# A change to a kernel

A Trainium2 kernel in raw Bass. Each change is traced through the code before it is run; then its result is given, and at the end why.

## The inputs

From the reference program:

~~~python
D_MODEL = 1024
BATCH = 1
SEQ = 1024
DEPTH = 2
DEC_BATCH = 8
DEC_SEQ = 16
PAST_LEN = 256
CHUNK = 64
QBLOCK = 128
RMS_EPS = 1e-6
NEG_BIG = -1e30
RWKV_HEADS = 8
RWKV_HEAD_DIM = 64
RWKV_WIDTH = RWKV_HEADS * RWKV_HEAD_DIM
DECAY_LORA = 64
AAA_LORA = 64
RWKV_SHIFT_WIDTH = 3 * RWKV_WIDTH + DECAY_LORA + AAA_LORA
GN_EPS = 64e-5
MLA_HEADS = 8
MLA_NOPE = 64
MLA_ROPE = 32
MLA_V = 64
MLA_Q_LORA = 384
MLA_KV_LORA = 256
MLA_WIDTH = MLA_HEADS * MLA_V
ROPE_THETA = 10000.0
SB_HEADS = 8
SB_HEAD_DIM = 64
SB_WIDTH = SB_HEADS * SB_HEAD_DIM
N_BRANCH = 3
IN_SIZES = (RWKV_SHIFT_WIDTH, RWKV_WIDTH, MLA_Q_LORA, MLA_KV_LORA, MLA_ROPE, MLA_WIDTH,
            SB_WIDTH, SB_WIDTH, SB_WIDTH, SB_WIDTH, N_BRANCH * D_MODEL)
D_IN = (RWKV_SHIFT_WIDTH + RWKV_WIDTH + MLA_Q_LORA + MLA_KV_LORA + MLA_ROPE + MLA_WIDTH
        + 4 * SB_WIDTH + N_BRANCH * D_MODEL)
RWKV_SIZES = (RWKV_WIDTH, RWKV_WIDTH, RWKV_WIDTH, DECAY_LORA, AAA_LORA)
~~~

The reference program's inputs, by name, type and shape:

~~~text
x_prompt: float32 [1, 1024, 1024]
x_sample: float32 [8, 16, 1024]
state_rwkv_wkv: float32 [2, 8, 8, 64, 64]
state_rwkv_shift: float32 [2, 8, 1, 1664]
cache_mla_ckv: float32 [2, 8, 256, 256]
cache_mla_krope: float32 [2, 8, 256, 32]
cache_sb_k: float32 [2, 8, 256, 8, 64]
cache_sb_v: float32 [2, 8, 256, 8, 64]
c_prompt: float32 [1, 1024]
c_sample: float32 [8, 1024]
w_ada: float32 [2, 1024, 3072]
b_ada: float32 [2, 3072]
norm_g: float32 [2, 1024]
w_in: float32 [2, 1024, 8480]
rwkv_mu: float32 [2, 1664]
rwkv_w0: float32 [2, 512]
rwkv_w_up: float32 [2, 64, 512]
rwkv_a0: float32 [2, 512]
rwkv_a_up: float32 [2, 64, 512]
rwkv_k_k: float32 [2, 512]
rwkv_k_a: float32 [2, 512]
rwkv_r_k: float32 [2, 512]
rwkv_gn_g: float32 [2, 512]
rwkv_gn_b: float32 [2, 512]
w_br_rwkv: float32 [2, 512, 1024]
mla_q_norm: float32 [2, 384]
mla_w_uq: float32 [2, 384, 768]
mla_kv_norm: float32 [2, 256]
mla_w_ukv: float32 [2, 256, 1024]
mla_qn_nope: float32 [2, 64]
mla_qn_rope: float32 [2, 32]
mla_kn_nope: float32 [2, 64]
mla_kn_rope: float32 [2, 32]
w_br_mla: float32 [2, 512, 1024]
w_br_sb: float32 [2, 512, 1024]
w_out: float32 [2, 1024, 1024]
~~~

## The kernel

This version passes the check below. Parts that the changes do not touch are left out, as marked.

~~~python
from contextlib import ExitStack, contextmanager
from dataclasses import dataclass
import numpy as np
import concourse.bass as bass
from concourse import mybir
ALU = mybir.AluOpType
ACT = mybir.ActivationFunctionType
AX = mybir.AxisListType
F32 = mybir.dt.float32
P = 128
D = 1024
KD = D // P
L = 2
TP = 1024
NB = 8
TS = 16
PAST = 256
T = TP + NB * TS
NT = T // P
NPT = TP // P
TG = 384
NTG = T // TG
HP = 4
# ... lines 24 to 47 left out
def shape_constants():
# ... lines 49 to 66 left out
    first = np.where(t < TP, t % 64 == 0, (t - TP) % TS == 0)
# ... lines 68 to 82 left out
        self.eng, self.own, self.n = eng, own, {}
    def __call__(self, ins, sem=None):
# ... lines 85 to 88 left out
class Stages:
    def __init__(self, nc):
        self.nc, self.k, self.first = nc, 0, None
    @contextmanager
    def stage(self, *names):
# ... lines 94 to 96 left out
        for n in names:
            sems.append(nc.alloc_semaphore(f"{n}_{self.k}", **({} if self.first is None else {"num": self.first + len(sems)})))
            self.first = sems[0].num
# ... lines 100 to 114 left out
def build(nc, A, O, only=None):
    with ExitStack() as ctx:
        def sbt(name, shape, dt=F32):
            return ctx.enter_context(nc.sbuf_tensor(name, shape, dt))
        S = Stages(nc)
        y_tail = nc.alloc_semaphore("y_tail_stored")
        ps = ctx.enter_context(nc.psum_tensor("banks", [P, 8, 512], F32))
# ... lines 122 to 134 left out
        with S.stage("consts_loaded", "c_loaded", "tanh_done", "silu_done", "cT_ready", "vec") as (block, sb, (consts_loaded, c_loaded, tanh_done, silu_done, cT_ready, vec)):
# ... lines 136 to 142 left out
            def _(act):
                act.wait_ge(c_loaded, 16)
                nc.scalar.activation(th[:, :], c[:, :], ACT.Tanh, scale=0.5).then_inc(tanh_done, 1)
# ... lines 146 to 153 left out
            def _(dve):
                own = InOrder(dve, vec)
                own(nc.vector.memset(cT[:, :, :], 0.0))
                dve.wait_ge(tanh_done, 1)
# ... lines 158 to 161 left out
        for l in range(LAYERS):
# ... lines 163 to 171 left out
            with nc.sbuf_tensor(f"w_gate_ahead_{S.k}", [P, 2, KD, P], F32) as wg0, nc.sbuf_tensor(f"w_gate_sums_ahead_{S.k}", [P, 3, KD // 2, P], F32) as wgs0:
# ... lines 173 to 175 left out
NC = 1 + NB
# ... lines 177 to 186 left out
def modulation(nc, S, A, l, ps, con, gates, x_state, hT, cT, E):
    ident = con("ident")
    V, ACTE, mm = nc.vector, nc.scalar, nc.tensor.matmul
# ... lines 190 to 193 left out
    with S.stage(*names) as (block, sb, (b_loaded, bg_loaded, gates_stored, w0_loaded, w1_loaded, w2_loaded, w3_loaded, x0_loaded, x1_loaded, x2_loaded, lora_loaded, shift_loaded, first_loaded,
# ... lines 195 to 204 left out
        gate = sb("gate", [P, 2, D])
# ... lines 206 to 209 left out
        def _(sp):
# ... lines 211 to 232 left out
            sp.dma_start(gates, gate[:, :, :]).then_inc(gates_stored, 16)
# ... lines 234 to 284 left out
        def _(act):
            own = InOrder(act, act_own)
            for q in range(3):
# ... lines 288 to 292 left out
                for i in range(3 * q, 3 * q + 3):
                    if i >= 2:
                        act.wait_ge(x_turned, i - 1)
                    ACTE.activation(xn[i % 2][:, :], X[:, i, :], ACT.Copy, scale=ss[:, i:i + 1]).then_inc(xn_done, 1)
# ... lines 297 to 300 left out
            def evacuate(n):
                act.wait_ge(projected, n + 1)
                for a, part_s, b in pad_parts(n):
                    src = ps[:, 2 + n, a]
                    if part_s is None:
                        ins = ACTE.activation(pad[:, b], src, ACT.Copy)
                    else:
                        ins = ACTE.activation(seqs(pad[:, b])[:, :, 1:], src.rearrange("p (b t) -> p b t", t=TS), ACT.Copy)
                ins.then_inc(evacuated, 1)
            def row(j):
                act.wait_ge(rows_ready, j + 1)
                ACTE.activation(gate[:, j // 2, 512 * (j % 2):512 * (j % 2) + 512], ps[:, (5, 6, 7, 2)[j], :], ACT.Copy).then_inc(rows_copied, 1)
# ... lines 313 to 322 left out
        def _(dve):
# ... lines 324 to 342 left out
            for q in range(2):
                ins = V.scalar_tensor_tensor(scaleT[:, 4 * q:4 * q + 4, :], turned[:, 2 + q], 1.0, g[:, 4 * q:4 * q + 4].unsqueeze(2).broadcast_to([P, 4, NC]), ALU.add, ALU.mult)
# ... lines 345 to 374 left out
def rwkv(nc, S, A, O, l, ps, con, hT, yg, zg, ahead, E, y_tail):
    with ExitStack() as ctx:
        def keep(name, shape):
            return ctx.enter_context(nc.sbuf_tensor(f"{name}_{S.k}", shape, F32))
        R = RwkvTiles(
# ... lines 380 to 383 left out
            Z=keep("z_solved", [P, NT, P]), kT=E.kT, w=E.w, wl=E.wl, sh=E.sh, S0=keep("sample_states", [P, NB * 64]), lora=E.lora, ends=E.ends, y_tail=y_tail)
# ... lines 385 to 446 left out
def rwkv_solve(nc, S, A, l, ps, con, T_, h, nx, tails):
    ident = con("ident")
    V, mm = nc.vector, nc.tensor.matmul
    RW, BK, vT, WS = T_.RW[h % 2], T_.BK, T_.vT, T_.WS
    TM, SI, SS, Z = T_.TM, T_.SI, T_.SS, T_.Z
    names = ("rows_ready", "rows_copied", "scores_ready", "sc_masked", "masked", "akv_ready", "akv_copied", "power_ready", "power_copied",
             "e_ready", "e_added", "xg_ready", "xg_copied", "q_ready", "q_added", "w_rows", "w_ready", "w_copied", "scores_read", "first_loaded", "vec", "act_own")
    with S.stage(*names) as (block, sb, (rows_ready, rows_copied, scores_ready, sc_masked, masked, akv_ready, akv_copied, power_ready, power_copied,
# ... lines 455 to 458 left out
        ET = [sb(f"inverseT{s}", [P, 2, 64]) for s in range(2)]
        LO = [sb(f"off_diagonal{s}", [P, 2, 64]) for s in range(2)]
        RH = [sb(f"rhs{s}", [P, 2, P]) for s in range(2)]
        XG = [sb(f"x_and_g{s}", [P, 3 * P]) for s in range(2)]
        Q = sb("q", [P, 2, P])
        WP = [sb(f"w_rows{s}", [P, P]) for s in range(2)]
        X = [xg[:, 0:P].rearrange("p (h n) -> p h n", h=2) for xg in XG]
        G = [xg[:, P:3 * P].rearrange("p (h n) -> p h n", h=2) for xg in XG]
# ... lines 467 to 607 left out
        def _(act):
            copy = nc.scalar.activation
            def rows(i):
# ... lines 611 to 616 left out
                copy(TM[:, i, 0:3, :].rearrange("p q n -> p (q n)"), ps[:, 3, P:4 * P], ACT.Copy).then_inc(rows_copied, 1)
# ... lines 618 to 640 left out
            def w(i):
# ... lines 642 to 644 left out
                if i == NPT:
                    copy(WS[:, :], ps[:, 2, 0:P], ACT.Copy).then_inc(w_copied, 1)
                else:
                    copy(RW[:, i, 2:6:3, :], ps[:, 2, 0:P].rearrange("p (s n) -> p s n", s=2), ACT.Copy).then_inc(w_copied, 1)
# ... lines 649 to 659 left out
        def _(dve):
# ... lines 661 to 699 left out
            def inverse(i, k):
# ... lines 701 to 703 left out
                for rc, e in inv_parts(i, k):
                    ins = V.tensor_tensor(ET[i % 2][rc, :, :], ET[i % 2][rc, :, :], by_head(e), ALU.add)
                own(ins, e_added)
            def solved(i, k):
# ... lines 708 to 717 left out
                if k == 7:
                    for rc, q in out_parts(i, k):
                        V.tensor_tensor(by_head(Z[rc, i, :]), g[rc, :, 64:P], by_head(q)[:, :, 64:P], ALU.add)
                    for rc, q in out_parts(i, k):
                        ins = V.tensor_tensor(by_head(WP[i % 2][rc, :]), g[rc, :, 0:64], by_head(q)[:, :, 0:64], ALU.add)
                    own(ins, w_rows)
                else:
                    for rc, q in out_parts(i, k):
                        ins = V.tensor_tensor(Q[rc, :, :], g[rc, :, :], by_head(q), ALU.add)
# ... lines 727 to 746 left out
Y_GROUPS = ((NPT, NT), (0, 3), (3, 6), (6, NPT))
# ... lines 748 to 755 left out
def rwkv_fused(nc, S, A, O, l, ps, con, hT, yg, zg, ahead, R, h, nx):
    ident = con("ident")
    V, ACTE = nc.vector, nc.scalar
# ... lines 759 to 764 left out
    with S.stage(*names) as (block, sb, (w0_loaded, w1_loaded, par_done, fill_ready, free0, free1, summed, exps_done,
# ... lines 766 to 784 left out
        if scan:
            RW, TM, SI, SS, Z = R.RW[h % 2], R.TM, R.SI, R.SS, R.Z
            Y = Z
            ST = sb("state", [P, P])
            S0 = R.S0
            SN = R.S0
            SD = sb("state_decayed", [P, P])
            U = sb("u_rows_sample", [P, P])
            wide = [sb(f"by_sequence{i}", [P, NB, 64]) for i in range(4)]
# ... lines 794 to 849 left out
        def _(pool):
            G = nc.gpsimd
            if not scan:
                G.memset(R.SS[:, :, :], 0.0)
            if scan:
                pool.wait_ge(z_sigmoid, 1)
                G.tensor_tensor(R.zs[h % 2][:, :], R.zs[h % 2][:, :], t[2][:, :], ALU.mult).then_inc(z_gated, 1)
            for n in range(NCK):
                if scan and n + 1 < NCK:
                    pool.wait_ge(s_scaled, n + 3)
                    G.tensor_tensor(SD[:, :], ST[:, :], R.pend[h % 2][:, n + 1:n + 2].broadcast_to([P, P]), ALU.mult).then_inc(sd_made, 1)
# ... lines 861 to 960 left out
        def _(act):
            own = InOrder(act, act_own)
            def evacuate(n):
# ... lines 964 to 975 left out
                elif kind == "z":
                    ACTE.activation(R.zs[nx % 2][:, c], src, ACT.Copy).then_inc(free[n % 2], 1)
                elif kind == "bs":
                    if g == 0:
                        act.wait_ge(r_done, 1)
                    ACTE.activation(rT[:, c], src, ACT.Copy).then_inc(free[n % 2], 1)
                else:
# ... lines 983 to 995 left out
                    ACTE.activation(raw_of[kind][:, c], src, ACT.Copy).then_inc(free[n % 2], 1)
# ... lines 997 to 999 left out
            for n in range(-1, NCK + 1):
# ... lines 1001 to 1028 left out
                if scan and n % 2 == 1 and 0 <= n < NCK:
# ... lines 1030 to 1033 left out
                    ACTE.activation(Y[64:P, i, :], ps[64:P, ub + 1, 0:P], ACT.Copy).then_inc(y_copied, 1)
# ... lines 1035 to 1041 left out
        def _(dve):
# ... lines 1043 to 1050 left out
            def group(q):
                first, end = Y_GROUPS[q]
# ... lines 1053 to 1065 left out
            def gate(q, bank, at=0):
# ... lines 1067 to 1102 left out
            for n in range(NCK + 1):
                if n == 0:
                    latent_gates(-1)
                if scan and n < NCK:
# ... lines 1107 to 1113 left out
                    for hh in range(2):
                        hc = slice(64 * hh, 64 * hh + 64)
                        ins = V.scalar_tensor_tensor(ST[hc, hc], ps[hc, 6, hc], R.pend[h % 2][hc, n:n + 1], SD[hc, hc], ALU.mult, ALU.add)
                    own(ins, s_scaled)
                latent_gates(n)
                if prep:
# ... lines 1120 to 1129 left out
                    for g in range(NTG):
                        if fill_chunk(FILL_AT["ss", g]) == n:
                            dve.wait_ge(fill_ready, FILL_AT["ss", g] + 1)
                            own(V.tensor_scalar(t[0][:, cols(g)], ps[:, FILL_AT["ss", g] % 2, 0:TG], 1e-24, None, ALU.max), maxed if g == NTG - 1 else None)
                            V.engine_nop().then_inc(free[FILL_AT["ss", g] % 2], 1)
# ... lines 1135 to 1173 left out
def latent_attention(nc, S, A, O, l, ps, con, hT, yg, zg, ahead):
    ident = con("ident")
    V, mm = nc.vector, nc.tensor.matmul
    NL = QL + KVL + RP
    with ExitStack() as ctx:
# ... lines 1179 to 1185 left out
        with S.stage(*names) as (block, sb, (wa_loaded, wb_loaded, wc_loaded, ahead_loaded, loaded, cached_loaded, wz0_loaded, wz1_loaded, wr_loaded, z_ready, z_sigmoid, z_made,
# ... lines 1187 to 1236 left out
            def _(pe):
                def gate(n):
# ... lines 1239 to 1304 left out
            def _(act):
                own = InOrder(act, act_own)
                def gate(n):
# ... lines 1308 to 1344 left out
            def _(dve):
                own = InOrder(dve, vec)
                def gate(n):
# ... lines 1348 to 1380 left out
LA_UNITS = [("s", 0, 0), ("s", 0, 1)] + [("p", i, hh) for i in reversed(range(NPT)) for hh in range(2)]
# ... lines 1382 to 1385 left out
def latent_pairs(nc, S, A, O, l, ps, con, latT, cqT, qr, zs, yg, zg, ahead):
    ident = con("ident")
    V, mm, Copy = nc.vector, nc.tensor.matmul, ACT.Copy
    scale = float(QK) ** -0.5
    NU, NK = len(LA_UNITS), PAST + P
# ... lines 1391 to 1407 left out
    bank, norms = [], []
# ... lines 1409 to 1436 left out
    with S.stage(*names) as (block, sb, (once_loaded, par_loaded, ahead_loaded, w0_loaded, w1_loaded, qa_loaded, qb_loaded, gate0_loaded, gate1_loaded,
# ... lines 1438 to 1442 left out
        K = [sb(f"keysT{hh}", [QK, ROWS]) for hh in range(2)]
        Q = [sb(f"queriesT{hh}", [QK, T]) for hh in range(2)]
        VR = sb("values", [P, NRT, P])
        QS = [sb(f"queries_by_sequence{hh}", [QK, NB, 32]) for hh in range(2)]
        E = [sb(f"exponentials{i}", [P, TP]) for i in range(3)]
        ET = sb("exponentialsT", [P, 4, 2, 4, P])
# ... lines 1449 to 1459 left out
        rsum = sb("row_sums", [P, U])
# ... lines 1461 to 1469 left out
        def _(sp):
# ... lines 1471 to 1480 left out
            def rope(h, low):
                if h >= HP:
                    return
                if h >= 1:
                    sp.wait_ge(scores_ready, NU * (h - 1) + (NU if low else 8))
# ... lines 1486 to 1489 left out
            def gate(h):
# ... lines 1491 to 1519 left out
        def _(pool):
            def by_sequence(h):
# ... lines 1522 to 1525 left out
                if h >= 1:
                    pool.wait_ge(scores_ready, NU * (h - 1) + 2)
                for hh in range(2):
                    for b in range(NB):
                        ins = nc.gpsimd.tensor_copy(QS[hh][:, b, TS * (b % 2):TS * (b % 2) + TS], Q[hh][:, TP + TS * b:TP + TS * b + TS])
                ins.then_inc(spread, 1)
# ... lines 1532 to 1535 left out
            for h in range(HP):
                if h < 2:
                    pool.wait_ge(gate_loaded[h], 16)
                for j in range(NPT + 1):
                    c = row_cols(j)
                    pool.wait_ge(ring_free, ring["o", NU * h + 2 * j + 1] + 1)
# ... lines 1542 to 1545 left out
        def _(pe):
# ... lines 1547 to 1578 left out
            def scores(u):
# ... lines 1580 to 1582 left out
                b0 = 2 * (u % 2)
# ... lines 1584 to 1618 left out
            def values(u):
# ... lines 1620 to 1625 left out
                half = (slice(0, 64), slice(64, P))
                if kind == "s":
# ... lines 1628 to 1634 left out
                    for x, hc in enumerate(half):
                        last = mm(ps[hc, out, 0:P], VR[:, NPT, hc], ET[:, s, x, 2, :], start=False, stop=True, skip_group_check=True)
                else:
                    if i == NPT - 1:
                        released(pe, find["value", h, LA_VALUES[-1]])
                    for j in range(i + 1):
                        for x, hc in enumerate(half):
# ... lines 1642 to 1666 left out
        def _(act):
            do = nc.scalar.activation
            def square(n):
# ... lines 1670 to 1673 left out
                do(sq[x % 2][:, :], ps[:, bank[n], 0:2 * P], ACT.Square, scale=0.125).then_inc(squared, 1)
            def root(n):
# ... lines 1676 to 1679 left out
                do(rs[x % 2][:, :], ps[:, bank[n], 2 * P:4 * P], ACT.Ln, bias=con("eps")[:, 0:1]).then_inc(rooted, 1)
                act.wait_ge(rooted, 2 * x + 1)
                do(rs[x % 2][:, :], rs[x % 2][:, :], ACT.Exp, scale=-0.5).then_inc(rooted, 1)
            def value_rows(n):
                kind, h, (first, count), step = fills[n]
                act.wait_ge(fill_ready, n + 1)
                if h >= 1:
                    last_pair = (0, 0, 0, 0, 2, 5, 8)[LA_VALUES.index((first, count))]
                    act.wait_ge(ring_ready, ring["o", NU * (h - 1) + 2 * last_pair + 1] + 1)
                do(VR[:, first:first + count, :].rearrange("p i n -> p (i n)"), ps[:, bank[n], 0:P * count], Copy).then_inc(free[bank[n]], 1)
            def exps(u):
# ... lines 1691 to 1695 left out
                do(E[u % 3][:, 0:width(u)], sbank(u)[:, 0:width(u)], ACT.Exp, bias=mx[:, u:u + 1], scale=scale, accum_out=rsum[:, u:u + 1]).then_inc(exps_done, 1)
            def columns(u):
                if u >= U:
                    return
                for g in range(groups(u)):
# ... lines 1701 to 1705 left out
                    do(ET[:, s % 4, units[u][3], 0:cnt, :].rearrange("p q n -> p (q n)"), ps[:, ring_bank(("t", u, g)), 0:P * cnt], Copy).then_inc(ring_free, 1)
            def rows(u):
# ... lines 1708 to 1716 left out
                do(OT[:, row_cols(j)], ps[:, ring_bank(("o", u)), 0:P], Copy).then_inc(ring_free, 1)
# ... lines 1718 to 1740 left out
        def _(dve):
            own = InOrder(dve, vec)
            own(V.tensor_tensor(other[:, :], con("dn_s")[:, 0:P], con("masi_s")[:, 0:P], ALU.add))
            own(V.tensor_scalar(other[:, :], other[:, :], -1.0, -NEG, ALU.add, ALU.mult))
            def norm(n):
# ... lines 1746 to 1750 left out
                if h >= 1:
                    dve.wait_ge(scores_ready, NU * (h - 1) + (2 if what == "past" or i == NPT else NU - 2 * i))
# ... lines 1753 to 1757 left out
                for to, gain, c, at in jobs:
                    for hh in range(2):
                        hc = slice(64 * hh, 64 * hh + 64)
                        ins = V.scalar_tensor_tensor(to[hh][0:64, c], ps[hc, bank[n], at], par[hc, gain:gain + 1], rs[x % 2][hc, at], ALU.mult, ALU.mult)
                ins.then_inc(free[bank[n]], 1)
# ... lines 1763 to 1791 left out
SB_UNITS = [("s", 0, 0), ("s", 0, 1)] + [("p", i, hh) for i in range(NPT) for hh in range(2)]
SB_UNITS_LAST = SB_UNITS[:2] + [("p", i, hh) for i in reversed(range(NPT)) for hh in range(2)]
def stick_breaking(nc, S, A, O, l, ps, con, hT, yg, ahead, wg0, wgs0):
    ident = con("ident")
    V, Copy, mm = nc.vector, ACT.Copy, nc.tensor.matmul
    NU, NK = len(SB_UNITS), PAST + P
# ... lines 1798 to 1801 left out
    at = {x: n for n, x in enumerate(pieces)}
    column = {"q": G_SQ, "k": G_SK, "v": G_SV, "z": G_ZC}
    bank = [(4, 5, FB)[n % 3] if n < 9 else FB for n in range(NTG * len(pieces))]
    uses = [bank[:n].count(bank[n]) for n in range(len(bank))]
    step_of = {n: -1 for n in range(9)}
    for h in range(HP):
        own = range(9 + 12 * h, min(21 + 12 * h, len(bank)))
        step_of.update({n: NU * h + SB_FILL_STEPS[q] for q, n in enumerate(own)})
# ... lines 1810 to 1820 left out
    before = [sum(groups(x) for x in range(u)) for u in range(len(units) + 1)]
    slot = lambda u, g: (before[u // 2 * 2] // 2 + g)
    pair_of_slot = [u // 2 for u in range(0, len(units), 2) for g in range(groups(u))]
    names = ("w0_loaded", "w1_loaded", "w2_loaded", "kc_loaded", "vc_loaded", "fill_ready", "free4", "free5", "free7", "zeroed", "spread",
             "gate_made", "z_ready", "taken", "weighed", "turned", "turned_copied", "o_ready", "o_copied", "gated",
             "kv_stored0", "kv_stored1", "y_stored0", "y_stored1", "wg_loaded", "wg_sums", "vec")
    with S.stage(*names) as (block, sb, (w0_loaded, w1_loaded, w2_loaded, kc_loaded, vc_loaded, fill_ready, free4, free5, free7, zeroed, spread,
                                         gate_made, z_ready, taken, weighed, turned, turned_copied, o_ready, o_copied, gated,
                                         kv_stored0, kv_stored1, y_stored0, y_stored1, wg_loaded, wg_sums, vec)):
# ... lines 1830 to 1833 left out
        Q = [sb(f"sb_queriesT{i}", [P, T]) for i in range(2)]
        K = [sb(f"sb_keysT{i}", [P, T]) for i in range(2)]
        VR = [sb(f"sb_values{i}", [P, NT, P]) for i in range(2)]
# ... lines 1837 to 1839 left out
        QS = sb("sb_queries_by_sequence", [P, NB, 32])
# ... lines 1841 to 1843 left out
        G = [sb(f"pass{i}", [P, TP]) for i in range(3)]
# ... lines 1845 to 1855 left out
        def _(sp):
# ... lines 1857 to 1863 left out
            def keys(h):
                if h >= HP:
                    return
                if h >= 1:
                    sp.wait_ge(z_ready, NU * (h - 1) + 2)
                sp.dma_start(KC[:, :], A["sbkT"][l, h]).then_inc(kc_loaded, 16)
            def values(h):
                if h >= HP:
                    return
                if h >= 1:
                    sp.wait_ge(o_ready, NU // 2 * (h - 1) + 1)
# ... lines 1875 to 1923 left out
        def _(pool):
            def by_sequence(h):
# ... lines 1926 to 1928 left out
                if h >= 1:
                    pool.wait_ge(z_ready, NU * (h - 1) + 2)
                for b in range(NB):
                    tok = slice(TP + TS * b, TP + TS * b + TS)
                    ins = nc.gpsimd.tensor_copy(QS[:, b, TS * (b % 2):TS * (b % 2) + TS], Q[h % 2][:, tok])
                ins.then_inc(spread, 1)
# ... lines 1935 to 1938 left out
            quarter_sums(nc.gpsimd, InOrder(pool, wg_sums), wg0, wgs0, KD // 2)
# ... lines 1940 to 1952 left out
        def _(pe):
# ... lines 1954 to 1969 left out
            def z(u):
# ... lines 1971 to 1975 left out
                half = (slice(0, 64), slice(64, P))
                if kind == "s":
# ... lines 1978 to 1980 left out
                    for b in range(NB):
                        for hh, hc in enumerate(half):
                            mm(ps[32 * (b // 2):32 * (b // 2) + 32, 2 * hh, 0:PAST], QS[hc, b, :], KC[hc, PAST * b:PAST * b + PAST], start=(b % 2 == 0), stop=(b % 2 == 1))
                    for hh, hc in enumerate(half):
                        mm(ps[:, 2 * hh, PAST:NK], Q[h % 2][hc, TP:T], K[h % 2][hc, TP:T], start=False, stop=True,
                           skip_group_check=True).then_inc(z_ready, 1)
                else:
                    n = P * (i + 1)
                    for a in range(0, n, 512):
                        e = min(a + 512, n)
                        for hh, hc in enumerate(half):
                            ins = mm(ps[:, 2 * hh + a // 512, 0:e - a], Q[h % 2][hc, P * i:P * i + P], K[h % 2][hc, a:e], start=True, stop=True)
                            if e == n:
                                ins.then_inc(z_ready, 1)
            def turns(u):
                pe.wait_ge(weighed, u + 1)
                for g in range(groups(u)):
# ... lines 1998 to 2002 left out
                    for q, a in enumerate(range(512 * g, min(512 * g + 512, width(u)), P)):
                        last = nc.tensor.transpose(ps[:, 4 + n % 2, P * q:P * q + P], B[u % 3][:, a:a + P], ident)
                    last.then_inc(turned, 1)
            def values(u):
# ... lines 2007 to 2012 left out
                if kind == "s":
                    s = slot(u, 0) % 4
                    released(pe, "v", h, 2)
                    pe.wait_ge(vc_loaded, 16 * (h + 1))
                    for b in range(NB):
                        tok = slice(TS * b, TS * b + TS)
                        for j in range(2):
                            for x in range(2):
                                hc = slice(64 * x, 64 * x + 64)
                                mm(ps[hc, OUT, tok], VC[:, 2 * b + j, hc], WT[:, s, x, j, tok], start=(b == 0 and j == 0), stop=False, skip_group_check=True)
                    for x in range(2):
                        hc = slice(64 * x, 64 * x + 64)
                        last = mm(ps[hc, OUT, 0:P], VR[h % 2][:, NPT, hc], WT[:, s, x, 2, :], start=False, stop=True, skip_group_check=True)
                else:
                    for j in range(i + 1):
                        for x in range(2):
                            hc = slice(64 * x, 64 * x + 64)
                            last = mm(ps[hc, OUT, 0:P], VR[h % 2][:, j, hc], WT[:, slot(u, j // 4) % 4, x, j % 4, :], start=(j == 0), stop=(j == i))
# ... lines 2031 to 2045 left out
        def _(act):
            copy = nc.scalar.activation
            def evacuate(n):
# ... lines 2049 to 2052 left out
                if g == 0 and h >= 2:
                    if kind in "kv":
                        act.wait_ge(kv_stored[h % 2], 32 * (h // 2))
                    if kind == "v":
                        act.wait_ge(o_ready, NU // 2 * (h - 1))
                    elif kind == "z":
                        act.wait_ge(gated, (NPT + 1) * (h - 1))
                    else:
                        act.wait_ge(z_ready, NU * (h - 1))
                if kind == "q":
                    ins = copy(Q[h % 2][:, c], src, Copy, scale=0.125)
                elif kind == "k":
                    ins = copy(K[h % 2][:, c], src, Copy)
                elif kind == "v":
                    ins = copy(VR[h % 2][:, 3 * g:3 * g + 3, :].rearrange("p i n -> p (i n)"), src, Copy)
                else:
# ... lines 2069 to 2071 left out
                    ins = copy(zraw[:, c], src, Copy)
                ins.then_inc(free[bank[n]], 1)
            def sigmoids(u):
# ... lines 2075 to 2080 left out
                copy(G[u % 3][:, 0:n], zbank(u)[:, 0:n], ACT.Sigmoid, scale=-1.0)
                copy(B[u % 3][:, 0:n], zbank(u)[:, 0:n], ACT.Sigmoid).then_inc(taken, 1)
            def columns(u):
                if not 0 <= u < len(units):
                    return
                for g in range(groups(u)):
                    m = before[u] + g
                    act.wait_ge(turned, m + 1)
                    if slot(u, g) >= 4:
                        act.wait_ge(o_ready, pair_of_slot[slot(u, g) - 4] + 1)
                    cnt = min(4, width(u) // P - 4 * g)
                    copy(WT[:, slot(u, g) % 4, units[u][3], 0:cnt, :].rearrange("p q n -> p (q n)"), ps[:, 4 + m % 2, 0:P * cnt], Copy).then_inc(turned_copied, 1)
            def rows(u):
# ... lines 2094 to 2100 left out
                copy(OT[h % 2][:, c], ps[:, OUT, 0:P], Copy).then_inc(o_copied, 1)
# ... lines 2102 to 2115 left out
        def _(dve):
            own = InOrder(dve, vec)
# ... lines 2118 to 2120 left out
            for u in range(len(units)):
# ... lines 2122 to 2125 left out
                V.tensor_tensor(G[k][:, last], G[k][:, last], can_pass, ALU.max)
                own(V.tensor_tensor(B[k][:, last], B[k][:, last], can_take, ALU.mult))
                mine = left[:, TP - n:TP + 1]
                own(V.tensor_tensor_scan(mine[:, 0:n][:, ::-1], G[k][:, 0:n][:, ::-1], zero[:, 0:1].broadcast_to([P, n]), 1.0, ALU.mult, ALU.add))
                own(V.tensor_tensor(B[k][:, 0:n], B[k][:, 0:n], mine[:, 1:n + 1], ALU.mult), weighed)
THALF = T // 2
TQ = T // 4
def quarter_sums(eng, own, w, s, half, sem=None):
    a11, a12, a21, a22 = (w[:, i, half * j:half * j + half, :] for i in range(2) for j in range(2))
    own(eng.tensor_tensor(s[:, 0], a21, a22, ALU.add))
    own(eng.tensor_tensor(s[:, 1], s[:, 0], a11, ALU.subtract))
    own(eng.tensor_tensor(a21, a11, a21, ALU.subtract))
    own(eng.tensor_tensor(s[:, 2], a12, s[:, 1], ALU.subtract), sem)
def merge(nc, S, A, l, ps, con, hT, yg, gates, x_in, x_out, wg0, wgs0):
# ... lines 2140 to 2149 stand in the diff
        HS = sb("h_sums", [P, 3, KD // 2, TQ])
        wg = [wg0, sb("w_gate1", [P, 2, KD, P])]
        wgs = [wgs0, sb("w_gate_sums1", [P, 3, KD // 2, P])]
        wb = [sb(f"w_branch{i}", [P, 2, HP, P]) for i in range(2)]
        wbs = [sb(f"w_branch_sums{i}", [P, 3, HP // 2, P]) for i in range(2)]
        gk = sb("gate_kept", [P, 3, TQ])
        bk = sb("branch_kept", [P, 3, TQ])
        gq = sb("gate_quarters", [P, 4, TQ])
        bq = sb("branch_quarters", [P, 3, TQ])
        t = [sb(f"update{i}", [P, 512]) for i in range(2)]
        gate = sb("gate", [P, 2, D])
        x = [sb(f"x_rows{i}", [P, 512]) for i in range(4)]
        wg_loaded, wb_loaded, y_loaded = (wg0_loaded, wg1_loaded), (wb0_loaded, wb1_loaded), (y0_loaded, y1_loaded)
# ... lines 2163 to 2169 stand in the diff
            return hT[:, :, THALF * n:THALF * n + 512]
        def x_half(x, n, i):
            return x_tile(x, i)[:, 512 * n:512 * n + 512]
        @block.sync
        def _(sp):
            for u, (tp, b, m) in enumerate(units):
                if u >= 2:
                    sp.wait_ge(products, 14 * (u - 2) + 7)
                for q in range(2 if u else 0):
                    sp.dma_start(wg[u % 2][:, q, :, :], A["w_cols"][l, G_GATE + KD * b + 2 * m + q]).then_inc(wg_loaded[u % 2], 16)
                if u >= 2:
                    sp.wait_ge(products, 14 * (u - 2) + 14)
                for q in range(2):
                    sp.dma_start(wb[u % 2][:, q, :, :], A["w_br"][l, 2 * m + q, :, b]).then_inc(wb_loaded[u % 2], 16)
                if u == 0:
                    sp.dma_start(Y[0][:, :, :], yg[0, :, :, 0:THALF].rearrange("h p t -> p h t")).then_inc(y_loaded[0], 16)
                    sp.dma_start(gate[:, :, :], gates).then_inc(gate_loaded, 16)
                if m == 1 and u + PER_Y < NU:
                    y = u // PER_Y + 1
                    tn, bn = divmod(y, 3)
                    if y >= 2:
                        sp.wait_ge(products, 14 * PER_Y * (y - 1))
                    sp.dma_start(Y[y % 2][:, :, :], yg[bn, :, :, THALF * tn:THALF * tn + THALF].rearrange("h p t -> p h t")).then_inc(y_loaded[y % 2], 16)
                if u == NU // 2 + 1:
                    sp.dma_start(w_half(0), A["w_out"][l, :, :, 0:512]).then_inc(w_out_loaded[0], 16)
            for j in range(4):
                sp.dma_start(x[j][:, :], x_half(x_in, *ups[j])).then_inc(x_moved[j], 16)
            sp.wait_ge(products, 14 * (NU - 1) + 7)
            sp.dma_start(w_half(1), A["w_out"][l, :, :, 512:D]).then_inc(w_out_loaded[1], 16)
            for j, (n, i) in enumerate(ups):
                sp.wait_ge(updated, 2 * (j + 1))
                sp.dma_start(x_half(x_out, n, i), x[j % 4][:, :]).then_inc(x_moved[j % 4], 16)
                if j >= 1 and j + 3 < len(ups):
                    sp.wait_ge(x_moved[(j - 1) % 4], 16 * (2 * ((j - 1) // 4) + 2))
                    sp.dma_start(x[(j - 1) % 4][:, :], x_half(x_in, *ups[j + 3])).then_inc(x_moved[(j - 1) % 4], 16)
            for j in range(4):
                sp.wait_ge(x_moved[j], 16 * 2 * len(range(j, len(ups), 4)))
        @block.gpsimd
        def _(pool):
            own = InOrder(pool, pool_own)
            G = nc.gpsimd
            for u in range(NU):
                if u >= 1:
                    pool.wait_ge(wg_loaded[u % 2], 32 * ((u + 1) // 2))
                    quarter_sums(G, own, wg[u % 2], wgs[u % 2], KD // 2, gate_sums)
                if u % PER_Y == 0:
                    y = u // PER_Y
                    pool.wait_ge(y_loaded[y % 2], 16 * (y // 2 + 1))
                    if y >= 2:
                        pool.wait_ge(products, 14 * PER_Y * (y - 1))
                    b11, b12, b21, b22 = (Y[y % 2][:, HP // 2 * i:HP // 2 * i + HP // 2, TQ * j:TQ * j + TQ] for i in range(2) for j in range(2))
                    s = YS[y % 2]
                    own(G.tensor_tensor(s[:, 0], b12, b11, ALU.subtract))
                    own(G.tensor_tensor(s[:, 1], b22, s[:, 0], ALU.subtract))
                    own(G.tensor_tensor(s[:, 2], b21, s[:, 1], ALU.subtract))
# ... lines 2225 to 2230 stand in the diff
                half = w.shape[1]
                for k in range(half):
                    ins = mm(ps[:, bank, 0:TQ], w[:, k, :], b[:, k, :], start=(first and k == 0), stop=(k == half - 1), skip_group_check=True)
                ins.then_inc(products, 1)
            for u, (tp, b, m) in enumerate(units):
                w, s, half = wg[u % 2], wgs[u % 2], KD // 2
                c1, c2 = cols(tp, 0), cols(tp, 1)
                if u >= 1:
                    pe.wait_ge(wg_loaded[u % 2], 32 * ((u + 1) // 2))
                    pe.wait_ge(tanh_done, 4 * u)
                product(0, w[:, 0, 0:half], hT[:, 0:half, c1], True, False)
                product(1, w[:, 0, half:KD], hT[:, half:KD, c1], True, True)
# ... lines 2243 to 2250 left out
                product(0, w[:, 1, 0:half], hT[:, 0:half, c2], False, False)
                pe.wait_ge(kept, 6 * u + 3)
                product(2, s[:, 2], hT[:, half:KD, c2], False, True)
                pe.wait_ge(added, 6 * u + 2)
                product(0, w[:, 1, half:KD], HS[:, 2], False, True)
                y = u // PER_Y
                w, s, half = wb[u % 2], wbs[u % 2], HP // 2
                Yb, Ys = Y[y % 2], YS[y % 2]
# ... lines 2259 to 2262 left out
                    pe.wait_ge(quarter_read, u)
                product(3, w[:, 0, 0:half], Yb[:, 0:half, c1], True, False)
                product(4, w[:, 0, half:HP], Yb[:, half:HP, c1], True, True)
                pe.wait_ge(branch_sums, u + 1)
                pe.wait_ge(y_sums, y + 1)
                pe.wait_ge(kept, 6 * u + 4)
                product(3, s[:, 1], Ys[:, 1], False, False)
                product(5, s[:, 0], Ys[:, 0], True, False)
                pe.wait_ge(kept, 6 * u + 5)
                product(3, w[:, 1, 0:half], Yb[:, 0:half, c2], False, False)
                pe.wait_ge(kept, 6 * u + 6)
# ... lines 2274 to 2293 stand in the diff
            def keep(u, j, dst, bank):
                act.wait_ge(products, 14 * u + j)
                do(dst, ps[:, bank, 0:TQ], ACT.Copy).then_inc(kept, 1)
            def tanh(u, q):
                act.wait_ge(added, 6 * u + q + 1)
                do(gq[:, q, :], gq[:, q, :], ACT.Tanh, scale=0.5).then_inc(tanh_done, 1)
            for u in range(NU):
                keep(u, 1, gk[:, 0, :], 0)
                keep(u, 3, gk[:, 1, :], 0)
                tanh(u, 0)
                keep(u, 4, gk[:, 2, :], 2)
                tanh(u, 1)
                tanh(u, 2)
                act.wait_ge(products, 14 * u + 7)
                if u >= 1:
                    act.wait_ge(quarter_read, u)
                do(gq[:, 3, :], ps[:, 0, 0:TQ], ACT.Tanh, scale=0.5).then_inc(tanh_done, 1)
                if u >= 1:
                    act.wait_ge(added, 6 * u)
# ... lines 2313 to 2318 stand in the diff
            def h_sum(tp):
                b11, b12, b21, b22 = (hT[:, KD // 2 * i:KD // 2 * i + KD // 2, cols(tp, j)] for i in range(2) for j in range(2))
                own(V.tensor_tensor(HS[:, 0], b12, b11, ALU.subtract))
                own(V.tensor_tensor(HS[:, 1], b22, HS[:, 0], ALU.subtract), h_sums)
                own(V.tensor_tensor(HS[:, 2], b21, HS[:, 1], ALU.subtract))
                own(V.tensor_tensor(b12, b22, b12, ALU.subtract), h_sums)
            def add(u, j, copied, dst, src, bank):
                dve.wait_ge(products, 14 * u + j)
                dve.wait_ge(kept, 6 * u + copied)
                own(V.tensor_tensor(dst, src, ps[:, bank, 0:TQ], ALU.add), added)
            h_sum(0)
            for u, (tp, b, m) in enumerate(units):
                def quarter(q, row, col, src, sem=None):
                    out = M[:, 2 * m + row, cols(tp, col)]
# ... lines 2333 to 2341 left out
                dve.wait_ge(tanh_done, 4 * u + 1)
                quarter(0, 0, 0, bq[:, 0, :])
                add(u, 12, 6, bq[:, 1, :], bk[:, 2, :], 3)
                if u == NU // 2 - 1:
                    h_sum(1)
                add(u, 13, 5, bq[:, 2, :], bk[:, 1, :], 5)
                dve.wait_ge(tanh_done, 4 * u + 3)
                quarter(1, 1, 1, bq[:, 1, :])
                quarter(2, 0, 1, bq[:, 2, :])
                dve.wait_ge(products, 14 * u + 14)
                dve.wait_ge(tanh_done, 4 * u + 4)
                quarter(3, 1, 0, ps[:, 3, 0:TQ], quarter_read)
                V.engine_nop().then_inc(merged, 1)
# ... lines 2355 to 2366 stand in the diff
def rows_first(w):
    return w.reshape(L, w.shape[1] // P, P, w.shape[2]).transpose(0, 2, 1, 3)
def lay_out(i):
    cat = np.concatenate
    col = {}
    at = 0
    for n, wd in (("shift", RW), ("zA", W0), ("lat", QL + KVL + RP), ("zB", W0), ("sq", W0), ("sk", W0), ("sv", W0), ("zC", W0), ("gates", 3 * D)):
        col[n] = i["w_in"][:, :, at:at + wd]
        at += wd
    a = {}
    a["x_prompt"], a["x_sample"] = i["x_prompt"], i["x_sample"]
# ... lines 2378 to 2388 left out
    vec = [i["rwkv_mu"][:, W0 * j:W0 * j + W0] for j in range(3)]
    vec += [i["rwkv_" + n] for n in ("w0", "a0", "k_k", "k_a", "r_k", "gn_g", "gn_b")]
    a["rw_par"] = np.stack(vec, -1).reshape(L, HP, P, 10)
# ... lines 2392 to 2441 left out
~~~

## The check

Each version is built for the chip and then run in the instruction-level simulator with its race detector on. The run must end, and the outputs must be finite and agree with the reference within bounds. A version can fail by a data race, a semaphore race, a deadlock, NaN or inf, wrong values, a read of memory that it has not written, or a refusal by the build. The simulator fills memory that was never written with NaN and refuses most reads of bytes that still belong to an earlier tile.

## Change 1, to the kernel above

~~~diff
--- before.py
+++ after.py
@@ -2140,10 +2140,10 @@
     V, mm = nc.vector, nc.tensor.matmul
     names = ("y0_loaded", "y1_loaded", "wg0_loaded", "wg1_loaded", "wb0_loaded", "wb1_loaded", "gate_sums", "branch_sums", "y_sums", "h_sums",
              "products", "kept", "tanh_done", "added", "quarter_read", "merged", "w_out0_loaded", "w_out1_loaded", "gate_loaded",
-             "x0_moved", "x1_moved", "x2_moved", "x3_moved", "updates", "update_read", "updated", "vec", "pool_own")
+             "x0_moved", "x1_moved", "x2_moved", "x3_moved", "updates", "updated", "out_products", "out_kept", "out_added", "out_row_sums", "out_sums", "vec", "pool_own")
     with S.stage(*names) as (block, sb, (y0_loaded, y1_loaded, wg0_loaded, wg1_loaded, wb0_loaded, wb1_loaded, gate_sums, branch_sums, y_sums, h_sums,
                                          products, kept, tanh_done, added, quarter_read, merged, w_out0_loaded, w_out1_loaded, gate_loaded,
-                                         x0_moved, x1_moved, x2_moved, x3_moved, updates, update_read, updated, vec, pool_own)):
+                                         x0_moved, x1_moved, x2_moved, x3_moved, updates, updated, out_products, out_kept, out_added, out_row_sums, out_sums, vec, pool_own)):
         M = sb("mergedT", [P, KD, T])
         Y = [sb(f"y_branch{i}", [P, HP, THALF]) for i in range(2)]
         YS = [sb(f"y_sums{i}", [P, 3, HP // 2, TQ]) for i in range(2)]
@@ -2163,7 +2163,13 @@
         w_out_loaded, x_moved = (w_out0_loaded, w_out1_loaded), (x0_moved, x1_moved, x2_moved, x3_moved)
         units = [(tp, b, m) for tp in range(2) for b in range(3) for m in range(KD // 2)]
         NU, PER_Y = len(units), KD // 2
-        ups = [(n, i) for n in range(2) for i in range(NT)]
+        NX = NPT // 2
+        ups = [(0, 0), (1, 0), *(u for x in range(NX) for u in ((0, 2 * x + 1), (1, 2 * x + 2), (1, 2 * x + 1), (0, 2 * x + 2)))]
+        wide = lambda ap, pattern: ap.rearrange(pattern)[:, 0:4 * 512].rearrange("p (k n) -> p k n", k=4)
+        BS = [wide(Y[0][:, :, :], "p h t -> p (h t)"), wide(wg[0][:, :, :, :], "p q k n -> p (q k n)"), wide(wg[1][:, :, :, :], "p q k n -> p (q k n)")]
+        ok = Y[1][:, :, :].rearrange("p h t -> p (h t)")[:, 0:3 * 512].rearrange("p (j n) -> p j n", j=3)
+        def row_pair(x):
+            return M[:, :, P * (2 * x + 1):P * (2 * x + 3)].rearrange("p k (q n) -> p q k n", q=2)
         def cols(tp, q):
             return slice(THALF * tp + TQ * q, THALF * tp + TQ * q + TQ)
         def w_half(n):
@@ -2225,6 +2231,24 @@
                     own(G.tensor_tensor(b12, b22, b12, ALU.subtract), y_sums)
                 pool.wait_ge(wb_loaded[u % 2], 32 * (u // 2 + 1))
                 quarter_sums(G, own, wb[u % 2], wbs[u % 2], HP // 2, branch_sums)
+            def row_sums(x):
+                if x >= 2:
+                    pool.wait_ge(out_products, 7 * (x - 1))
+                quarter_sums(G, own, row_pair(x), wgs[x % 2], KD // 2, out_row_sums)
+            pool.wait_ge(merged, NU // 2)
+            pool.wait_ge(products, 14 * (NU - 1) + 7)
+            row_sums(0)
+            for n in range(2):
+                pool.wait_ge(w_out_loaded[n], 16)
+            b11, b12, b21, b22 = (w_half(j)[:, KD // 2 * i:KD // 2 * i + KD // 2, :] for i in range(2) for j in range(2))
+            own(G.tensor_tensor(BS[0], b12, b11, ALU.subtract))
+            own(G.tensor_tensor(BS[1], b22, BS[0], ALU.subtract), out_sums)
+            own(G.tensor_tensor(BS[2], b21, BS[1], ALU.subtract))
+            pool.wait_ge(updates, 2)
+            own(G.tensor_tensor(b12, b22, b12, ALU.subtract), out_sums)
+            pool.wait_ge(merged, NU)
+            for x in range(1, NX):
+                row_sums(x)
         @block.tensor
         def _(pe):
             def product(bank, w, b, first, last):
@@ -2274,20 +2298,38 @@
                 product(5, s[:, 2], Yb[:, half:HP, c2], False, True)
                 pe.wait_ge(added, 6 * u + 5)
                 product(3, w[:, 1, half:HP], Ys[:, 2], False, True)
-            banks = (6, 7, 0, 1)
             pe.wait_ge(merged, NU // 2)
-            for j, (n, i) in enumerate(ups):
-                if i == 0:
-                    pe.wait_ge(w_out_loaded[n], 16)
-                if j == 2:
-                    pe.wait_ge(tanh_done, 4 * NU)
-                if j == 4:
+            for n in range(2):
+                pe.wait_ge(w_out_loaded[n], 16)
+                for k in range(KD):
+                    last = mm(ps[:, 6 + n, :], M[:, k, 0:P], w_half(n)[:, k, :], start=(k == 0), stop=(k == KD - 1))
+                last.then_inc(updates, 1)
+            def out_product(bank, w, b, first, last):
+                for k in range(KD // 2):
+                    ins = mm(ps[:, bank, :], w[:, k, :], b[:, k, :], start=(first and k == 0), stop=(k == KD // 2 - 1), skip_group_check=True)
+                ins.then_inc(out_products, 1)
+            half = KD // 2
+            b11, b12, b21, b22 = (w_half(j)[:, half * i:half * i + half, :] for i in range(2) for j in range(2))
+            for x in range(NX):
+                w, s, b0 = row_pair(x), wgs[x % 2], 3 * (x % 2)
+                if x == 0:
                     pe.wait_ge(merged, NU)
-                if j >= 4:
-                    pe.wait_ge(update_read, j - 3)
-                for k in range(KD):
-                    last = mm(ps[:, banks[j % 4], :], M[:, k, P * i:P * i + P], w_half(n)[:, k, :], start=(k == 0), stop=(k == KD - 1))
-                last.then_inc(updates, 1)
+                if x >= 2:
+                    pe.wait_ge(out_added, 4 * (x - 1))
+                out_product(b0, w[:, 0, 0:half], b11, True, False)
+                out_product(b0 + 1, w[:, 0, half:KD], b21, True, True)
+                pe.wait_ge(out_row_sums, x + 1)
+                pe.wait_ge(out_sums, 1)
+                pe.wait_ge(out_kept, 3 * x + 1)
+                out_product(b0, s[:, 1], BS[1], False, False)
+                out_product(b0 + 2, s[:, 0], BS[0], True, False)
+                pe.wait_ge(out_sums, 2)
+                pe.wait_ge(out_kept, 3 * x + 2)
+                out_product(b0, w[:, 1, 0:half], b12, False, False)
+                pe.wait_ge(out_kept, 3 * x + 3)
+                out_product(b0 + 2, s[:, 2], b22, False, True)
+                pe.wait_ge(out_added, 4 * x + 2)
+                out_product(b0, w[:, 1, half:KD], BS[2], False, True)
         @block.scalar
         def _(act):
             do = nc.scalar.activation
@@ -2313,6 +2355,16 @@
                 keep(u, 8, bk[:, 0, :], 3)
                 keep(u, 10, bk[:, 1, :], 3)
                 keep(u, 11, bk[:, 2, :], 5)
+            def out_keep(x, n, j, read):
+                act.wait_ge(out_products, 7 * x + n)
+                if x >= 1:
+                    act.wait_ge(out_added, 4 * (x - 1) + read)
+                do(ok[:, j, :], ps[:, 3 * (x % 2) + (0, 0, 2)[j], :], ACT.Copy).then_inc(out_kept, 1)
+            act.wait_ge(products, 14 * NU)
+            for x in range(NX):
+                out_keep(x, 1, 0, 1)
+                out_keep(x, 3, 1, 3)
+                out_keep(x, 4, 2, 2)
         @block.vector
         def _(dve):
             own = InOrder(dve, vec)
@@ -2355,12 +2407,24 @@
             dve.wait_ge(gate_loaded, 16)
             own(V.tensor_scalar(gate[:, :, :], gate[:, :, :], 0.5, None, ALU.mult))
             put = InOrder(dve, updated)
-            for j, (n, i) in enumerate(ups):
-                dve.wait_ge(updates, j + 1)
+            def update(j, source, read=None):
+                n, i = ups[j]
+                put(V.tensor_tensor(t[j % 2][:, :], source, gate[:, int(i == NPT), 512 * n:512 * n + 512], ALU.mult))
+                if read is not None:
+                    V.engine_nop().then_inc(read, 1)
                 dve.wait_ge(x_moved[j % 4], 16 * (2 * (j // 4) + 1))
-                put(V.tensor_tensor(t[j % 2][:, :], ps[:, (6, 7, 0, 1)[j % 4], :], gate[:, int(i == NPT), 512 * n:512 * n + 512], ALU.mult))
-                V.engine_nop().then_inc(update_read, 1)
                 put(V.tensor_tensor(x[j % 4][:, :], x[j % 4][:, :], t[j % 2][:, :], ALU.add))
+            for n in range(2):
+                dve.wait_ge(updates, n + 1)
+                update(n, ps[:, 6 + n, :])
+            for x_ in range(NX):
+                for j, (n, kept_n, slot, bank) in enumerate(((2, 1, 0, 1), (5, 3, 2, 0), (6, 2, 1, 2))):
+                    dve.wait_ge(out_products, 7 * x_ + n)
+                    dve.wait_ge(out_kept, 3 * x_ + kept_n)
+                    own(V.tensor_tensor(t[j % 2][:, :], ok[:, slot, :], ps[:, 3 * (x_ % 2) + bank, :], ALU.add), out_added)
+                    update(2 + 4 * x_ + j, t[j % 2][:, :])
+                dve.wait_ge(out_products, 7 * x_ + 7)
+                update(2 + 4 * x_ + 3, ps[:, 3 * (x_ % 2), :], out_added)
 def pieces(w):
     k, n = w.shape[-2:]
     return w.reshape(*w.shape[:-2], k // P, P, n // P, P).transpose(0, 3, 2, 1, 4)
~~~

### Trace

1. The hunks, in order.
   - Names: `update_read` goes; `out_products`, `out_kept`, `out_added`, `out_row_sums` and `out_sums` come.
   - Setup: `ups` is reordered. `BS` is laid over `Y[0]`, `wg[0]` and `wg[1]`, `ok` over `Y[1]`, and `row_pair` is a view of `M`.
   - Pool: sums of M into `wgs`, sums of the output weights into `BS`, with in-place writes of a21 in `M` and b12 in `hT`.
   - PE: two direct products in banks 6 and 7, then seven products per row pair in banks 0-2 or 3-5.
   - ACT: three copies per pair into `ok`.
   - DVE: `update`, three adds per pair signalling `out_added`, and a fourth `out_added` increment from an `engine_nop`.

2. Is every output tile produced once? `NX` = 4. `ups` has 2 + 16 = 18 entries. x=0 gives (0,1),(1,2),(1,1),(0,2); x=3 gives (0,7),(1,8),(1,7),(0,8). Rows 0 to 8 appear with both halves, so 18 tiles are covered.

3. Is the algebra right? `quarter_sums` gives S1=a21+a22, S2=S1-a11, a21:=a11-a21 and S4=a12-S2. Pool gives T1=b12-b11, T2=b22-T1, b21-T2 and b12:=b22-b12.
   - Bank b0 holds a11·b11, then adds S2·T2 (U2), then a21'·b12' (U3), then a22·(b21-T2), which is c21.
   - Bank b0+1 holds a12·b21. Bank b0+2 holds S1·T1, then adds S4·b22.
   - DVE entry (2,1,0,1) gives a11·b11+a12·b21 = c11, for (0,2x+1). Entry (5,3,2,0) gives S1·T1+U3 = c22, for (1,2x+2). Entry (6,2,1,2) gives U2+S1·T1+S4·b22 = c12, for (1,2x+1). Bank b0 at the end is c21, for (0,2x+2).
   All four match `ups`.

4. Do the borrowed tiles fit, and are they free? `Y[0]` has 4·576 = 2304 elements and 2048 are taken; `wg[i]` has exactly 2·8·128 = 2048; `ok` takes 1536 of 2304. Pool waits `products` 14·23+7, so unit 23's gate products are done and both `wg` and `wgs` are free. `Y[0]` was last used by units 16-19. ACT writes `ok` after `products` 14·24, so unit 23's reads of `Y[1]` are done.

5. Is `M` written before the sums read it? `row_sums(0)` reads columns 128:384, inside the first half (0:576), after `merged` reaches 12. `row_sums(1)` reads 384:640 and follows `pool.wait_ge(merged, NU)`. Row 0, which the direct products read, lies in no pair. For x≥2 the wait `out_products, 7 * (x - 1)` frees `wgs[x % 2]`.

6. Is b12 changed too early? The direct product needs the original b12 in `w_half(1)`; Pool waits `updates` 2 before overwriting it. PE uses the new b12 and `BS[2]` after `out_sums` 2. BS[0] and BS[1] are finished at `out_sums` 1. No cycle: the direct products need only `merged` 12 and the two loads.

7. PSUM banks. PE starts bank 0 after `merged` 24, which covers DVE's read of bank 3 and its wait for the last tanh on bank 0. Product 3 waits `out_kept` 3x+1, product 5 waits 3x+2, product 6 waits 3x+3, and product 7 waits `out_added` 4x+2, after DVE has read U3. Pair 2 returns to bank 0 after `out_added` 4, which follows the c21 read. No two engines meet in a bank by these waits.

8. `ok` reuse: at x=1 slot 0 waits `out_added` 1, slot 1 waits 3 and slot 2 waits 2. The adds read slots in the order 0, 2, 1, so the counts agree.

9. Now the DVE queue. The add writes `t`, and the next instruction reads that same `t`:
   `own(V.tensor_tensor(t[j % 2][:, :], ok[:, slot, :], ..., ALU.add), out_added)` and then `put(V.tensor_tensor(t[j % 2][:, :], source, gate[...], ALU.mult))`.
   Indices agree: update index 2+4x+j has the parity of j. What orders the read after the write? There is no explicit wait between them; only the one inside `own`. The body of `InOrder.__call__` is left out, but its state is printed: `self.eng, self.own, self.n = eng, own, {}`, a count table per instance, used with a `sem` that stands in for `own`. That is a count per semaphore of the increments issued through this object.

10. Do those counts keep up with `out_added`? The fourth increment of each pair is `V.engine_nop().then_inc(read, 1)` with `read=out_added`, outside `own`, so the table misses it.
    - x_=0: adds are counted 1, 2, 3, and the semaphore reads 1, 2, 3 after each. The waits are exact. The nop then makes it 4.
    - x_=1, j=0: the table says 4, and the semaphore is already 4 before this add completes. The wait is satisfied at once.
    - x_=1, j=1: the table says 5; the preceding add alone has already brought the semaphore to 5.
    - x_=3: the table says 10, 11, 12 while the true values after the adds are 13, 14, 15. The shortfall is three.
    So from the second pair on, the multiplication is issued with no completed wait on the add that produced its input.

11. Could program order on DVE suffice? The Trainium skill's VectorE page says the drain does not make a same-engine read-after-write safe, and that a semaphore or an intervening op is needed. No instruction stands between the add and the multiply. The `put` wait after the previous pair covers earlier updates only, and the `x_moved` wait comes after the multiply. Nothing closes this.

12. Do other new sums mix counters? `out_sums` and `out_row_sums` are incremented only through Pool's `own`; `updated` only through `put`. The older nops signal `merged` and similar semaphores which are not seen passed to `own`. PE and ACT thresholds on `out_added` count all four increments per pair and are right for the true total.

13. Operand legality: Pool touches only SBUF; each DVE add has one PSUM input; row-pair views keep partitions in dim 0. SBUF allocation is unchanged.

14. Ranking. Algebra, bank use, reuse and progress hold. The one fault is the undercounted wait on `out_added` from x_=1, leaving write and read of `t[0]`, then `t[1]`, unordered on DVE. It arises on every schedule and a race detector should name it before values are compared. The residual doubt is the unseen body of `InOrder`. The forecast is a data race.

Verdict before the run: it fails with a data race (chance of passing: 12 in 100).

### Result

The version failed with a data race.

~~~text
RaceCondition: Single-core race (core 0)
READ(update0_15) without proper synchronization with prior op WRITE(update0_15) which is DVE instruction #2349, but this READ is only synchronized with DVE instructions through #2348.
Prior Instruction I-21950 : DVE TensorTensor wait:S[out_kept_15]>=4 out=[dt.float32@update0_15_set:[[512, 128], [1, 512]]] in=[dt.float32@y_branch1_15_set:[[2304, 128], [1, 512]], dt.float32@banks_set+2048:[[4096, 128], [1, 512]]] op=AluOpType.add  update:S[out_added_15]++1
Current Instruction I-21952 : DVE TensorTensor wait:S[out_added_15]>=4 out=[dt.float32@update0_15_set:[[512, 128], [1, 512]]] in=[dt.float32@update0_15_set:[[512, 128], [1, 512]], dt.float32@gate_15_set:[[2048, 128], [1, 512]]] op=AluOpType.mult  update:S[updated_15]++1
~~~

## Trying a fix

Step 10 found it: `update0_15` is `t[0]` at x_=1, the write waits `out_kept_15` >= 4, and the multiply's `out_added_15` >= 4 counts the nop, not write #2349. A repair must enter that nop in the count table of `own`.

~~~diff
--- before.py
+++ after.py
@@ -2412,5 +2412,5 @@
                 put(V.tensor_tensor(t[j % 2][:, :], source, gate[:, int(i == NPT), 512 * n:512 * n + 512], ALU.mult))
                 if read is not None:
-                    V.engine_nop().then_inc(read, 1)
+                    own(V.engine_nop(), read)
                 dve.wait_ge(x_moved[j % 4], 16 * (2 * (j // 4) + 1))
                 put(V.tensor_tensor(x[j % 4][:, :], x[j % 4][:, :], t[j % 2][:, :], ALU.add))
~~~

With the nop issued through `own`, the adds of the second pair wait for 5, 6 and 7 and those of the last for 13, 14 and 15, their true counts. Totals stay four per pair, so the thresholds of PE and ACT hold and no new cycle arises. The extra wait is on an increment already issued. The risks are the unprinted body of `InOrder`, likely indifferent to the kind of instruction, and a fault or an error bound hidden so far. Chance of passing: 87 in 100.

The patched version passed the check.

The pass confirms that the uncounted nop was the fault, and no second one showed in the simulator; the patched version was not run on a chip. The patch cures it. Entering the nop in the table is not the only repair, as "must" suggests: an explicit wait for the true count, 4·x_+j+1, after each add would order the read too. The added wait on the nop's own increment gives up nothing of the change, since `put` already waits for the multiply before it. How `own` treats a nop was a guess at left-out lines, and the pass bears it out. No other printed place needs mending.

## Why change 1 failed

A Vector read of what the preceding Vector instruction wrote needs a wait that cannot be met before that write has completed, or an explicit drain between the two; the Trainium skill's VectorE page says that the drain that follows every Vector op by itself is no such fence. Before the change each product was read straight from PSUM, `put` ordered the multiply before its add, and the nops raised `update_read`, which no printed helper counted. The skill's trn2 measurement with a tensor input read only a tile's tail and saw its last columns stale; this multiply reads the whole tile, so stale data here is not shown.

The trace in hindsight. The trace reached the real cause before the run. Steps 9 to 11 decided it, and their figures hold on a recount: 10, 11 and 12 in the table against 13, 14 and 15 in truth at x_=3. Step 9 inferred the body of `InOrder`, which is left out; the wait value in the message and the pass of the one-line repair bear that inference out. The patched version keeps the bank, `ok` and `BS` schedules of steps 4 to 8 unchanged, so the simulator accepts them.

To carry over. When a helper derives its wait values from its own count of a semaphore's increments, check that a change adds no increment of that semaphore outside the helper ahead of a later wait that the helper takes from that count; here each bypass made every later wait of `own` on `out_added` one lower than it should be.
